# A change to a kernel

A Trainium2 kernel in Tile. Each change is traced through the code before it is run; then its result is given, and at the end why.

## The inputs

From the reference program:

~~~python
D_MODEL = 1024
BATCH = 1
SEQ = 1024
DEPTH = 1
DSW_GROUPS = ((128, 1), (512, 4), (2048, 16))
N_DSW_GROUPS = 3
DSW_HEADS_PER_GROUP = 4
DSW_HEAD_DIM = 64
DSW_BLOCK = 128
DSW_QKV_WIDTH = N_DSW_GROUPS * DSW_HEADS_PER_GROUP * DSW_HEAD_DIM
DSW_OUT_WIDTH = DSW_HEADS_PER_GROUP * DSW_HEAD_DIM
ROPE_THETA = 10000.0
GDN_HEADS = 8
GDN_HEAD_DIM = 128
GDN_WIDTH = GDN_HEADS * GDN_HEAD_DIM
GDN_CONV = 4
GDN_CHUNK = 64
D_FF = 2816
EPS = 1e-6
IN_WIDTHS = (DSW_QKV_WIDTH, DSW_QKV_WIDTH, DSW_QKV_WIDTH,
             3 * GDN_WIDTH,
             GDN_HEADS, GDN_HEADS,
             GDN_WIDTH,
             D_MODEL, D_MODEL)
D_IN = sum(IN_WIDTHS)
kernel_name = "hybrid_dilated_swa_gated_deltanet_macaron"
_drawn_inputs = setup_inputs
def setup_inputs(seed: int = 0) -> dict:
    key = jax.random.key(seed)
    ks = jax.random.split(key, 20)
    f32 = jnp.float32
    def nrm(k, shape, fan_in):
        return jax.random.normal(k, shape, f32) * (fan_in ** -0.5)
    def gain(k, shape):
        return 1.0 + 0.01 * jax.random.normal(k, shape, f32)
    dt = jnp.exp(jax.random.uniform(ks[9], (DEPTH, GDN_HEADS), f32, np.log(1e-3), np.log(1e-1)))
    return {
        "x": jax.random.normal(ks[0], (BATCH, SEQ, D_MODEL), f32),
        "ffn1_norm": gain(ks[1], (DEPTH, D_MODEL)),
        "ffn1_w_gate": nrm(ks[2], (DEPTH, D_MODEL, D_FF), D_MODEL),
        "ffn1_w_up": nrm(ks[3], (DEPTH, D_MODEL, D_FF), D_MODEL),
        "ffn1_w_down": nrm(ks[4], (DEPTH, D_FF, D_MODEL), D_FF),
        "mix_norm": gain(ks[5], (DEPTH, D_MODEL)),
        "w_in": nrm(ks[6], (DEPTH, D_MODEL, D_IN), D_MODEL),
        "gdn_conv_w": nrm(ks[7], (DEPTH, GDN_CONV, 3 * GDN_WIDTH), GDN_CONV),
        "gdn_a_log": jnp.log(jax.random.uniform(ks[8], (DEPTH, GDN_HEADS), f32, 1.0, 16.0)),
        "gdn_dt_bias": dt + jnp.log(-jnp.expm1(-dt)),
        "gdn_out_norm": gain(ks[10], (DEPTH, GDN_HEAD_DIM)),
        "w_branch_a": nrm(ks[11], (DEPTH, DSW_OUT_WIDTH, D_MODEL), DSW_OUT_WIDTH),
        "w_branch_b": nrm(ks[12], (DEPTH, GDN_WIDTH, D_MODEL), GDN_WIDTH),
        "w_out": nrm(ks[13], (DEPTH, D_MODEL, D_MODEL), D_MODEL),
        "ffn2_norm": gain(ks[14], (DEPTH, D_MODEL)),
        "ffn2_w_gate": nrm(ks[15], (DEPTH, D_MODEL, D_FF), D_MODEL),
        "ffn2_w_up": nrm(ks[16], (DEPTH, D_MODEL, D_FF), D_MODEL),
        "ffn2_w_down": nrm(ks[17], (DEPTH, D_FF, D_MODEL), D_FF),
        "final_norm": gain(ks[18], (D_MODEL,)),
    }
def setup_inputs(seed=0):
    import zlib
    import numpy as np
    out = dict(_drawn_inputs(seed))
    spreads = {}
    factors = {'ffn1_norm': 8.0,
     'mix_norm': 8.0,
     'gdn_out_norm': 8.0,
     'ffn2_norm': 8.0,
     'final_norm': 5.804}
    for name, (base, spread) in spreads.items():
        noise = np.random.default_rng([zlib.crc32(name.encode()), seed]).standard_normal(out[name].shape)
        drawn = base * np.exp(spread * noise) if base else spread * noise
        out[name] = __import__('jax').numpy.asarray(drawn.astype(out[name].dtype))
    for name, factor in factors.items():
        out[name] = (out[name] * factor).astype(out[name].dtype)
    return out
~~~

## The kernel

This version passes the check below. Parts that the changes do not touch are left out, as marked.

~~~python
from contextlib import ExitStack, contextmanager
import numpy as np
import concourse.bass as bass
import concourse.tile as tile
from concourse import mybir
F32 = mybir.dt.float32
F32R = mybir.dt.float32r
I32 = mybir.dt.int32
AF = mybir.ActivationFunctionType
ALU = mybir.AluOpType
AX = mybir.AxisListType
P = 128
T = 1024
D = 1024
DFF = 2816
KT = D // P
NT = T // P
EPS = 1e-6
# ... lines 19 to 27 left out
def const_arrays():
# ... lines 29 to 43 left out
    ident = np.eye(P, dtype=np.float32)
# ... lines 45 to 47 left out
    masks = np.concatenate([ident, incl, strict, unit.reshape(P, 256), band, pair], 1)
    return {"rope": np.ascontiguousarray(rope), "masks": np.ascontiguousarray(masks)}
class Kern:
    pass
class Quarters:
    def __init__(self):
        self.q = {}
    def __getitem__(self, idx):
        _, k, c = idx
        kk = k if isinstance(k, int) else slice(k.start % 4, (k.stop - 1) % 4 + 1)
# ... lines 58 to 61 left out
def new_h(C, th):
    for n, h in (("H", C.hH), ("L", C.hL)):
# ... lines 64 to 75 left out
TILES = {"ka": 9, "xp": 2, "U": 2, "Tm": 1, "vb": 1, "g": 1}
def t4(C, tag, dt=F32):
    return C.mx.tile([P, T + (32 if tag == "Tm" else 4)], dt, name=tag, tag=tag, bufs=TILES[tag])
def t4c(C, tag, dt=F32):
    return t4(C, tag, dt)[:, :T].rearrange("p (c t) -> p c t", t=P)
def rsqrt_cols(C, ssq, scale, eps, n, tag):
# ... lines 82 to 89 left out
    for _ in range(3):
# ... lines 91 to 94 left out
def load_w(C, *parts):
    nc = C.nc
    raw = C.wp.tile([P, 2048], F32, name="fraw", tag="fraw", bufs=2)
# ... lines 98 to 105 left out
def proj(C, wk, a, tag, kt=KT, xs=None):
    nc = C.nc
    ps = psum(C, tag)
    c = slice(a * 512, a * 512 + 512)
    for k in range(kt):
        h, l = wk(k)
        xh, xl = xs[k] if xs else (C.hH[:, k, c], C.hL[:, k, c])
        for i, (x, w) in enumerate(((xh, h), (xl, h), (xh, l))):
# ... lines 114 to 118 left out
def load_gain(C, g):
    gB = C.tp.tile([P, D + 96], F32, name="gB", tag="gB", bufs=1)[:, :D]
    C.nc.sync.dma_start(gB, bass.AP(tensor=g.tensor, offset=g.offset, ap=[[0, P], [1, D]]))
    return gB
def row(C, pool, name, tag, bufs):
    if pool is C.fx:
        tag, bufs = "big", 12
    return pool.tile([P, D], F32, name=name, tag=tag, bufs=bufs)
def rstd(C, x_t, pool):
    sq = row(C, pool, "sq", "sq", 1)
    ssq = C.tp.tile([P, 1], F32, name="ssq", tag="ssq", bufs=4)
    C.nc.scalar.activation(sq, x_t, AF.Square, accum_out=ssq)
    return rsqrt_cols(C, ssq, 1.0 / D, EPS, 1, "rn")[0]
def make_h(C, x_t, t, gB, pool, bufs):
    nc = C.nc
    xs = row(C, pool, "xg", "xg", bufs)
    r = rstd(C, x_t, pool)
    nc.vector.scalar_tensor_tensor(xs, x_t, r, gB, op0=ALU.mult, op1=ALU.mult)
    def turn():
        for q in range(2):
            ps = psum(C, "tA")
            for f in range(4):
                nc.tensor.transpose(ps[:, f * P:f * P + P], xs[:, (q * 4 + f) * P:(q * 4 + f) * P + P], C.ident)
            v = ps.rearrange("p (f t) -> p f t", t=P)
            split_to(C, C.hH[:, q * 4:q * 4 + 4, t * P:t * P + P], C.hL[:, q * 4:q * 4 + 4, t * P:t * P + P], v)
    return turn
def ff_split(C, src, n=512):
# ... lines 146 to 149 left out
    if len(src.shape) == 3:
        h, l = [v.rearrange("p (k n) -> p k n", n=src.shape[2]) for v in (h, l)]
# ... lines 152 to 154 left out
def ff_rings(C):
    for name, n, dt, bufs in (("fH", 512, F32R, 9), ("fL", 512, F32R, 9), ("fraw", 2048, F32, 2)):
        C.wp.tile([P, n], dt, name=name, tag=name, bufs=bufs)
def ff_raw(C, src, b):
    raw = C.wp.tile([P, 2048], F32, name="fraw", tag="fraw", bufs=2)
    v = raw[:, :src.shape[1] * b].rearrange("p (a b) -> p a b", b=b)
# ... lines 161 to 167 left out
def ff_sums(C, p, a11, a12, a21, a22):
    tt = C.nc.vector.tensor_tensor
    s1, s2, s3 = [ff_e(C) for _ in range(3)]
# ... lines 171 to 180 left out
def ff_plain(C, W, a, n=512, f0=0):
    nc = C.nc
    acc = [(psum(C, "mm"), psum(C, "tC")) for _ in W]
    for n0 in range(0, 512, n):
        for wpair, pair in zip(W, acc):
            for halves, ps in zip(wpair, pair):
                c = slice(a * 512 + n0, a * 512 + n0 + n)
                for k in range(KT):
                    H, L = [v[:, k % 4 * P:k % 4 * P + P] for v in halves[k // 4]]
                    for i, (x, w) in enumerate(((C.hH, H), (C.hL, H), (C.hH, L))):
                        nc.tensor.matmul(ps[:, n0:n0 + n], w, x[:, k, c], start=k == 0 and i == 0, stop=k == KT - 1 and i == 2)
    res = []
    for j, (pg, pu) in enumerate(acc):
# ... lines 194 to 198 left out
        elif f0 + j == 1:
            ff_keep(C, 4, 0, sg)
        res.append(sg)
    return res
def ff_blocks(C):
    nc = C.nc
    T1, T2, T3 = [[] for _ in range(3)]
    for i, T in ((2, T2), (1, T1), (3, T3)):
        for q in range(2):
            h, l = [C.fx.tile([P, 2, 512], F32R, name=f"t{i}{n}", tag="big", bufs=12) for n in "HL"]
            T += [(h[:, k], l[:, k]) for k in range(2)]
    hH, hL = C.hH, C.hL
    lo, hi = slice(0, 512), slice(512, 1024)
    B11, B21, B22, B12 = [[(hH[:, k0 + k, ts], hL[:, k0 + k, ts]) for k in range(4)]
                          for k0, ts in ((0, lo), (4, lo), (4, hi), (0, hi))]
    keep = []
    def sums(ks):
        for k in ks:
            r = []
            for kk, ts in ((k, lo), (k, hi), (4 + k, lo), (4 + k, hi)):
                v = ff_e(C)
                nc.vector.tensor_tensor(out=v, in0=hH[:, kk, ts].bitcast(F32), in1=hL[:, kk, ts].bitcast(F32), op=ALU.add)
                r.append(v)
# ... lines 222 to 229 left out
            keep.append(r21)
    def last():
        for k, v in enumerate(keep):
            split_to(C, *B12[k], v)
    return {1: B11, 2: B21, 3: B22, 4: B12, 5: T1, 6: T2, 7: T3}, sums, last
# ... lines 235 to 237 left out
def ff_pair(C, wg, wu, f0, steps):
# ... lines 239 to 241 left out
    for w in (wg, wu):
        raw = ff_raw(C, cols(w, f0 * P, 256), 256)
        A.append([raw[:, q * 4:q * 4 + 4, m * P:m * P + P] for m in (0, 1) for q in (0, 1)])
    left = [{}, {}]
    s3 = [None, None]
    def prepare(n, i):
        a11, a12, a21, a22 = A[i]
        if n == 1:
            left[i][1] = ff_split(C, a11)
        elif n == 6:
# ... lines 252 to 255 left out
            left[i][6] = ff_split(C, a11)
        elif n == 5:
            left[i][5] = ff_split(C, a21)
        elif n == 7:
            left[i][7] = ff_split(C, s3[i])
        elif n == 2:
            left[i][2] = ff_split(C, a12)
        elif n == 4:
            left[i][4] = ff_split(C, a22)
        else:
            tt(out=a12, in0=a12, in1=a11, op=ALU.subtract)
            left[i][3] = ff_split(C, a12)
# ... lines 268 to 271 left out
    return weights, ff_products(C, f0, left, steps)
def ff_products(C, f0, left, steps):
    nc = C.nc
    tt = nc.vector.tensor_tensor
    early = steps is FIRST
# ... lines 277 to 279 left out
    ready = []
    def made(n, v):
        if n:
            ff_keep(C, n, p, v)
        ready.append(v)
        if len(ready) == 4:
            ff_sums(C, p, g11[0], p1[0], u2[0], u3[0])
    act = nc.scalar.activation
    def run(B, chosen):
        for n, b, opens in chosen:
            for i in (0, 1):
# ... lines 291 to 293 left out
                H, L = left[i][n]
                for k in range(4):
                    xH, xL = B[n][k]
                    h, l = [v[:, k * P:k * P + P] for v in (H, L)]
                    for q, (x, w) in enumerate(((xH, h), (xL, h), (xH, l))):
# ... lines 299 to 303 left out
                elif n == 6:
# ... lines 305 to 308 left out
                elif n == 7:
# ... lines 310 to 317 left out
                elif n == 2:
                    if i == 0:
                        g11.append(ff_e(C))
# ... lines 321 to 324 left out
                elif n == 4:
# ... lines 326 to 331 left out
                elif n == (5 if early else 3):
# ... lines 333 to 339 left out
def ff_hidden(C, wg, wu, first, pre, begin):
    if begin:
        ff_plain(C, first, 0, 256)
    B, sums, last = ff_blocks(C)
    sums(range(3))
    a2 = []
    for f, pair in enumerate(first):
        a2 += ff_plain(C, [pair], 1, f0=f)
    a1 = [ff_e(C) for _ in range(2)]
# ... lines 349 to 356 left out
    last()
    products(B, FIRST[3:])
    for f0 in range(4, NF, 2):
        weights, products = ff_pair(C, wg, wu, f0, STEPS)
        weights([n for n, _, _ in STEPS])
# ... lines 362 to 371 left out
HOMES = ((0, 0, 3, 4, "H00", 0), (0, 0, 7, 4, "L00", 0),
         (0, 0, 0, 3, "H10", 0), (1, 1, 0, 1, "H10", 3), (0, 1, 0, 4, "H01", 0), (1, 1, 1, 4, "L10", 0),
         (0, 1, 4, 4, "L01", 0), (1, 1, 5, 4, "L11", 0), (0, 1, 8, 3, "H11", 0), (1, 1, 9, 1, "H11", 3))
class Down:
    def __init__(self, C, wd):
        self.C = C
        self.wd = wd.rearrange("(p o k) n -> o k p n", o=2, k=P)
        self.lefts = {}
        self.raws = {}
        self.home = {}
        self.quarters = {}
        self.ops = []
    def left(self, n, p, tag="e"):
        if (n, p) not in self.lefts:
            v = ff_e(self.C, "hid", F32R, tag)
# ... lines 387 to 389 left out
    def src(self, i, j, p0, n):
        return self.wd[i][:, p0:p0 + n, j * 512:j * 512 + 512]
    def stream(self, i, j, p0, n):
        raw = ff_raw(self.C, self.src(i, j, p0, n), 512)
        for k in range(n):
            self.raws[i, j, p0 + k] = raw[:, k]
    def start(self, stage):
        if stage:
            self.load_home(0)
            for p in range(3, 6):
                self.left(1, p)
            self.load_home(1)
            return
        for p in range(3):
            self.left(1, p, "s3")
        self.stream(0, 0, 0, 3)
    def load_home(self, g):
        i, j, p0, n, name, k0 = HOMES[g]
# ... lines 408 to 410 left out
        self.C.nc.sync.dma_start(v, self.src(i, j, p0, n))
        for k in range(n):
            self.home[i, j, p0 + k] = v[:, k]
    def right(self, n, p):
        C = self.C
        tt = C.nc.vector.tensor_tensor
        b11, b12, b22 = [self.home.get((i, j, p)) for i, j in ((0, 0), (0, 1), (1, 1))]
        if b22 is None and n in (6, 5, 3):
            self.stream(1, 1, p, 1)
            b22 = self.raws.pop((1, 1, p))
        if n == 1:
            v = self.raws.pop((0, 0, p)) if p < 3 else b11
        elif n == 2:
            v = self.low(p)
        elif n == 6:
# ... lines 426 to 428 left out
        elif n == 7:
            v = b12
        elif n == 5:
            tt(out=b12, in0=b22, in1=b11, op=ALU.subtract)
            v = b12
        elif n == 3:
# ... lines 435 to 438 left out
    def low(self, p):
        if p % 4 == 0:
            self.stream(1, 0, p, min(4, NPAIR - p))
        return self.raws.pop((1, 0, p))
# ... lines 443 to 445 left out
    def operands(self, n, p):
        C = self.C
        v = self.left(n, p)
# ... lines 449 to 452 left out
    def mms(self, ps, ops, p, j):
        (xh, xl), (h, l) = ops
        m = slice(j * P, j * P + P)
        for i, (x, w) in enumerate(((xh, h), (xh, l), (xl, h))):
            self.C.nc.tensor.matmul(ps, x[:, m], w, start=p == 0 and i == 0, stop=p == NPAIR - 1 and i == 2)
    def prepare(self, upto):
        while len(self.ops) <= min(upto, len(ORDER) * NPAIR - 1):
            i = len(self.ops)
            self.ops.append(self.operands(ORDER[i // NPAIR], i % NPAIR))
    def product(self, idx, evict, outer=0, side=None):
        ps = [psum(self.C, tag) for tag in DOWN_BANKS[idx % 2]]
        i0 = idx * NPAIR
        for p in range(NPAIR - outer):
            if side is not None:
                side(p)
# ... lines 468 to 476 left out
def ff_down(C, x_dram, D_, done, mid=None):
    nc = C.nc
    acc = [None] * NT
    def part(t, n):
        if acc[t] is None:
            acc[t] = row(C, C.fx, "acc", None, None)
        return acc[t][:, n * 512:n * 512 + 512]
    def add(out, ps, base):
        nc.vector.scalar_tensor_tensor(out, ps, 0.5, base, op0=ALU.mult, op1=ALU.add)
    def e1(j, ps):
        nc.scalar.mul(part(j, 1), ps, 0.5)
    def e2(j, ps):
        add(part(j, 0), ps, part(j, 1))
    def e6(j, ps):
        add(part(j, 1), ps, part(j, 1))
    def e7(j, ps):
        add(part(4 + j, 0), ps, part(j, 1))
    def e5(j, ps):
        add(part(4 + j, 1), ps, part(4 + j, 0))
        add(part(j, 1), ps, part(j, 1))
    def residual(t):
        xt = row(C, C.fx, "xt", None, None)
        nc.sync.dma_start(xt, x_dram[t * P:t * P + P])
        nc.vector.tensor_tensor(out=acc[t], in0=acc[t], in1=xt, op=ALU.add)
    def e3(j, ps):
        add(part(j, 1), ps, part(j, 1))
        done(j, acc[j])
        acc[j] = None
    def e4(j, ps):
        add(part(4 + j, 0), ps, part(4 + j, 0))
# ... lines 507 to 511 left out
    def side(p):
# ... lines 513 to 515 left out
    D_.product(0, e1, side=homes)
# ... lines 517 to 520 left out
    D_.product(5, e3, side=side)
    D_.product(6, e4, LAST, mid)
def consts(C, I):
    nc = C.nc
    C.ident = C.cp.tile([P, P + 336], F32, name="ident")[:, :P]
    nc.sync.dma_start(C.ident, I["masks"][:, 0:P])
    C.magic = C.cp.tile([P, 16], I32, name="magic")
    nc.vector.memset(C.magic, 0x5f3759df + 1)
def seq_tokens(t, rows, b, prev=False):
    return t[rows, (b - 1 if prev else b) * P:(b + 1) * P]
def values(C, I, w_in, g):
    nc = C.nc
    n = 256
    W = []
    with band(C, "bulk"):
        for k0 in (0, 4):
            halves = load_w(C, (lambda r: r[:, :4 * n].rearrange("p (k n) -> p k n", n=n),
                                cols(w_in, C_VA + g * 256, 256)[:, k0:k0 + 4, :]))
            W += [[v[:, i * n:i * n + n] for v in pair] for pair in halves for i in range(2)]
        for b in range(NT):
            ps = psum(C, "mm")
            for k in range(KT):
                for i, (h, w) in enumerate(((C.hH, 0), (C.hH, 1), (C.hL, 0))):
                    nc.tensor.matmul(ps[:, :n], h[:, k, b * P:b * P + P], W[k][w],
                                     start=k == 0 and i == 0, stop=k == KT - 1 and i == 2)
            v = C.at.tile([P, 256], F32, name="vs", tag="vs", bufs=2)
            nc.scalar.copy(v, ps[:, :256])
            nc.sync.dma_start(C.vd[g - 1][b * P:b * P + P, :], v)
        V = [None] * NT
        for q in range(2):
            Vt = t4(C, "ka")[:, :T].rearrange("p (b n) -> p b n", n=256)
            if g == 1:
                src = C.vd[0][q * 512:q * 512 + 512, :].rearrange("(i r) f -> i r f", r=4)
            else:
                src = C.vd[1].rearrange("(i r) f -> i r f", r=8)[:, q * 4:q * 4 + 4, :]
            nc.sync.dma_start(Vt, src)
            for r in range(4):
                V[2 * r + q if g == 1 else q * 4 + r] = Vt[:, r, :]
    return V
def decay_cols(C, I):
# ... lines 561 to 563 left out
        return C.mx.tile([P, NT, HEADS], dt, name=name)
# ... lines 565 to 571 left out
    for i, nm in enumerate(("gdn_dt_bias", "gdn_a_log")):
        src = I[nm]
        nc.sync.dma_start(prm[:, i, :], bass.AP(tensor=src.tensor, offset=src.offset, ap=[[0, P], [1, HEADS]]))
    C.beta = col("beta")
    raw = C.logit[:, :, 0:8]
# ... lines 577 to 585 left out
    nc.vector.tensor_tensor(out=u, in0=C.logit[:, :, 8:16], in1=prm[:, 0:1, :].to_broadcast([P, NT, HEADS]), op=ALU.add)
# ... lines 587 to 606 left out
    ps = psum(C, "tA")
    for i, m in enumerate((C.incl, C.strict, ones)):
# ... lines 609 to 614 left out
class First:
    def __init__(self, C, w_in):
        self.C = C
        self.w_in = w_in
        self.H, self.L = [C.fx.tile([P, KT, 272], F32R, name=n, tag=n, bufs=1) for n in ("vH", "vL")]
    def weights(self):
        C = self.C
        for q in range(2):
            raw = C.wp.tile([P, 2048], F32, name="fraw", tag="fraw", bufs=2)[:, :4 * 272].rearrange("p (k n) -> p k n", n=272)
            ks = slice(q * 4, q * 4 + 4)
# ... lines 625 to 627 left out
    def blocks(self, bs):
        C = self.C
        for b in bs:
            ps = psum(C, "tM")
            for k in range(KT):
                for i, (h, w) in enumerate(((C.hH, self.H), (C.hH, self.L), (C.hL, self.H))):
# ... lines 634 to 638 left out
def first_values(C):
    V = []
    with band(C, "att"):
        C.nc.sync.dma_start(C.logit, C.v0d[:, 256:272].rearrange("(b p) f -> p b f", p=P))
    with band(C, "bulk"):
        for q in range(2):
            Vt = t4(C, "ka")[:, :T].rearrange("p (b n) -> p b n", n=256)
# ... lines 646 to 648 left out
def rope_tile(C, w_in, c0, g):
    nc = C.nc
    raw, sw, out = t4(C, "xp")[:, :T], t4(C, "vb")[:, :T], t4(C, "ka")[:, :T]
# ... lines 652 to 656 left out
    with band(C, "att"):
# ... lines 658 to 663 left out
        elif g == 1:
# ... lines 665 to 672 left out
def attention_pair(C, w_in, g, hp, V):
# ... lines 674 to 676 left out
    with band(C, "att"):
        for b in range(NT):
            prev = (g == 0 and b > 0) or (g == 1 and b % 2 == 1)
            nk = 256 if prev else P
            mask = C.pair if g == 2 else (C.band if prev else C.band[:, P:])
            nj = nk // P
            o = C.at.tile([P, 132], F32, name="o", tag="o", bufs=3)
            nm = C.at.tile([P, 2], F32, name="nm", tag="nm", bufs=3)
            s = C.at.tile([P, 2, 256], F32, name="s", tag="s", bufs=3)
            ps = [psum(C, "tC") for _ in range(2)]
            for h in range(2):
                rows = slice(h * 64, h * 64 + 64)
                nc.tensor.matmul(ps[h][:, :nk], seq_tokens(q, rows, b), seq_tokens(k, rows, b, prev),
                                 start=True, stop=True)
            for h in range(2):
                nc.vector.tensor_tensor_reduce(s[:, h, :nk], ps[h][:, :nk], mask, 1.0, NEG, op0=ALU.add, op1=ALU.max,
# ... lines 693 to 698 left out
            for h in range(2):
                for j in range(nj):
                    c = (h * nj + j) * P
                    nc.tensor.transpose(pt[:, c:c + P], s[:, h, j * P:j * P + P], C.ident)
            pT = C.at.tile([P, 512], F32, name="pT", tag="pT", bufs=2)
            nc.vector.tensor_copy(pT[:, :2 * nk], pt[:, :2 * nk])
            po = psum(C, "tA")
            for h in range(2):
                for j in range(nj):
                    vb = b - 1 + j if prev else b
                    c = hp * P + h * 64
                    nc.tensor.matmul(po[:, h * 64:h * 64 + 64], pT[:, (h * nj + j) * P:(h * nj + j) * P + P],
                                     V[vb][:, c:c + 64], start=j == 0, stop=j == nj - 1)
# ... lines 712 to 715 left out
            elif g == 1:
# ... lines 717 to 721 left out
def combine(C):
    nc = C.nc
    for t in range(NT):
        oc = C.ms.tile([P, 792], F32, name="oc", tag="xs", bufs=2).rearrange("p (g q f) -> p g q f", g=3, q=2)
        for g in range(3):
            nc.sync.dma_start(oc[:, g], C.od[g][t * P:t * P + P])
        m, l = oc[:, :, :, 128:130], oc[:, :, :, 130:132]
# ... lines 729 to 741 left out
        for q in range(2):
            ov = oc[:, :, q, 0:128].rearrange("p g (h d) -> p g h d", d=64)
            nc.vector.tensor_tensor(out=ov, in0=ov, in1=e[:, :, q, :].unsqueeze(3).to_broadcast([P, 3, 2, 64]), op=ALU.mult)
        yv = y.rearrange("p (q f) -> p q f", q=2)
        nc.vector.tensor_tensor(out=yv, in0=oc[:, 0, :, 0:128], in1=oc[:, 1, :, 0:128], op=ALU.add)
        nc.vector.tensor_tensor(out=yv, in0=yv, in1=oc[:, 2, :, 0:128], op=ALU.add)
        ps = psum(C, "tA")
        for f in range(2):
            nc.tensor.transpose(ps[:, f * P:f * P + P], y[:, f * P:f * P + P], C.ident)
# ... lines 751 to 764 left out
    xp = t4(C, "xp")
# ... lines 766 to 781 left out
def ssq_tokens(C, src, kd, out):
    nc = C.nc
    for q in range(2):
        ps = psum(C, "tA")
        for c in range(4):
            nc.tensor.transpose(ps[:, c * P:c * P + P], src[:, q * 4 + c, :], C.ident)
# ... lines 788 to 791 left out
        if kd is not None:
            nc.scalar.copy(kd[:, q * 4:q * 4 + 4, :], v)
def gdn_segments(C, h):
    nc = C.nc
    segs = []
    for q in range(2):
        sg = C.ms.tile([P, 2, 4, P], F32R, name="seg", tag="xs", bufs=2)
        for i, gx in enumerate((C.gH, C.gL)):
            nc.vector.tensor_tensor(out=sg[:, i], in0=C.incl.unsqueeze(1).to_broadcast([P, 4, P]),
                                    in1=gx[:, q * 4:q * 4 + 4, h].bitcast(F32).unsqueeze(2).to_broadcast([P, 4, P]), op=ALU.mult)
        segs.append(sg)
    return segs
def gdn_decay(C, segs):
    nc = C.nc
    Dm = C.tp.tile([P, D + 96], F32, name="Dm", tag="gB", bufs=1)[:, :D].rearrange("p (c t) -> p c t", t=P)
    for q, sg in enumerate(segs):
        ps = psum(C, "tA")
# ... lines 809 to 812 left out
        nc.gpsimd.affine_select(out=d, in_=d, pattern=[[0, 4], [1, P]], compare_op=ALU.is_ge, fill=0.0,
                                base=0, channel_multiplier=-1)
    return Dm
def gdn_inverse_blocks(C, N, h):
    nc = C.nc
    nb, ud = C.nbd[h % 2], C.ud[h % 2]
    for b in range(4):
        dst = bass.AP(tensor=nb.tensor, offset=nb.offset + b * 8192, ap=[[32, 32], [1024, 8], [1, 32]])
        nc.sync.dma_start(dst, N[b * 32:b * 32 + 32, :, b * 32:b * 32 + 32])
    M = t4(C, "Tm")
    for g in range(4):
        nc.sync.dma_start(M[g * 32:g * 32 + 32, :T], nb)
    nc.vector.memset(M[:, 0:T:33], 1.0)
# ... lines 826 to 843 left out
    for g in range(4):
        dst = bass.AP(tensor=ud.tensor, offset=ud.offset + g * 32, ap=[[1024, 32], [128, 8], [1, 32]])
        nc.sync.dma_start(dst, Tx[g * 32:g * 32 + 32])
    Um = t4c(C, "U")
    nc.gpsimd.memset(Um, 0.0)
    for b in range(4):
        src = bass.AP(tensor=ud.tensor, offset=ud.offset + b * 8192, ap=[[32, 32], [1024, 8], [1, 32]])
        nc.sync.dma_start(Um[b * 32:b * 32 + 32, :, b * 32:b * 32 + 32], src)
    Tm = t4c(C, "Tm")
    nc.vector.transpose(Tm.rearrange("p c t -> p (c t)"), Um.rearrange("p c t -> p (c t)"))
    return Tm, Um
def gdn_merge(C, N, Tm, Um):
    nc = C.nc
    def rows(ps, n):
        return ps[:, :4 * n].rearrange("p (c t) -> p c t", t=n)
    half = (slice(0, 4), slice(4, 8))
    quads = [(slice(b, b + 32), slice(b + 32, b + 64)) for b in (0, 64)]
    ps = psum(C, "tM")
    W = C.gd.tile([P, NT, 32], F32, name="W", tag="W", bufs=2)
    for lo, hi in quads:
        for c in range(NT):
            nc.tensor.matmul(ps[hi, c * 32:c * 32 + 32], N[lo, c, hi], Tm[lo, c, lo], start=True, stop=True)
        nc.vector.tensor_copy(W[hi], ps[hi, :256].rearrange("p (c t) -> p c t", t=32))
    ps = psum(C, "tM")
    for lo, hi in quads:
        for c in range(NT):
            nc.tensor.matmul(ps[hi, c * 32:c * 32 + 32], Um[hi, c, hi], W[hi, c, :], start=True, stop=True)
        nc.vector.tensor_copy(Tm[hi, :, lo], ps[hi, :256].rearrange("p (c t) -> p c t", t=32))
        nc.vector.transpose(Um[lo, :, hi], Tm[hi, :, lo])
    Ws = []
    for q in range(2):
        ps = psum(C, "tM")
        for c in range(4):
            nc.tensor.matmul(ps[64:, c * 64:c * 64 + 64], N[:64, q * 4 + c, 64:], Tm[:64, q * 4 + c, :64], start=True, stop=True)
        W = C.gd.tile([P, 4, 64], F32, name="W", tag="W", bufs=2)
        nc.vector.tensor_copy(W[64:], rows(ps, 64)[64:])
        Ws.append(W)
    for q in range(2):
        ps = psum(C, "tM")
        for c in range(4):
            nc.tensor.matmul(ps[:64, c * 64:c * 64 + 64], Ws[q][64:, c, :], Um[64:, q * 4 + c, 64:], start=True, stop=True)
        nc.scalar.copy(Um[:64, half[q], 64:], rows(ps, 64)[:64])
class Head:
    pass
def gdn_keys(C, w_in, h, Dm):
# ... lines 889 to 891 left out
    with band(C, f"h{h}"):
        ssq = C.gd.tile([P, 16], F32, name="gssq", tag="gssq", bufs=2)
        X.k = t4c(C, "ka")
        gdn_conv(C, w_in, C_KB + h * P, 8 + h, X.k)
        X.kd = t4c(C, "ka")
        ssq_tokens(C, X.k, X.kd, ssq[:, 0:8])
        X.q = t4c(C, "ka")
# ... lines 899 to 910 left out
        X.N, X.A = t4c(C, "ka"), t4c(C, "ka")
# ... lines 912 to 923 left out
def gdn_inverse(C, X):
    with band(C, f"h{X.h}"):
        Tm, X.U = gdn_inverse_blocks(C, X.N, X.h)
        gdn_merge(C, X.N, Tm, X.U)
def gdn_values(C, w_in, X):
    nc = C.nc
    h = X.h
    with band(C, f"h{h}"):
        vT = C.ms.tile([P, NT, P], F32, name="vT", tag="xs", bufs=2)
        gdn_conv(C, w_in, C_VB + h * P, 16 + h, vT)
        X.vb = t4c(C, "vb")
        for q in range(2):
            ps = psum(C, "tA")
            for c in range(4):
                nc.tensor.transpose(ps[:, c * P:c * P + P], vT[:, q * 4 + c, :], C.ident)
            nc.vector.tensor_tensor(out=X.vb[:, q * 4:q * 4 + 4, :], in0=ps.rearrange("p (c t) -> p c t", t=P),
                                    in1=X.nk[:, q * 4:q * 4 + 4].unsqueeze(2).to_broadcast([P, 4, P]), op=ALU.mult)
def gdn_gate(C, w_in, X):
    nc = C.nc
    h = X.h
    with band(C, "bulk"):
        W = load_w2(C, cols(w_in, C_GG + h * P))
        X.g = t4(C, "g")[:, :T]
# ... lines 947 to 949 left out
def gdn_scan(C, X):
# ... lines 951 to 954 left out
    with band(C, f"h{h}"):
        S = None
        o = X.vb
        for c in range(NT):
            if S is None:
                R = X.vb[:, c, :]
            else:
# ... lines 962 to 964 left out
                nc.vector.scalar_tensor_tensor(R, pk[:, :P], C.neG[:, c, h:h + 1], X.vb[:, c, :], op0=ALU.mult, op1=ALU.add)
# ... lines 966 to 970 left out
            nc.tensor.matmul(pv[:, :P], X.U[:, c, :], R, start=True, stop=True)
            v2 = sc("v2")
            nc.vector.tensor_copy(v2, pv[:, :P])
            if c < NT - 1:
# ... lines 975 to 977 left out
                if S is None:
# ... lines 979 to 983 left out
            if S is None:
# ... lines 985 to 996 left out
        ro, _ = rsqrt_cols(C, so2[:, 0], 1.0 / P, EPS, NT, "ro")
        nc.vector.tensor_tensor(out=ro, in0=ro, in1=X.so, op=ALU.mult)
        nc.vector.tensor_tensor(out=o, in0=o, in1=ro.unsqueeze(2).to_broadcast([P, NT, P]), op=ALU.mult)
        for q in range(2):
            ps = psum(C, "tC")
            for c in range(4):
                nc.tensor.transpose(ps[:, c * P:c * P + P], o[:, q * 4 + c, :], C.ident)
            sl = slice(q * 512, q * 512 + 512)
            nc.vector.scalar_tensor_tensor(X.g[:, sl], ps, C.gon, X.g[:, sl], op0=ALU.mult, op1=ALU.mult)
        nc.sync.dma_start(C.ybd[h], X.g)
def gdn_consts(C, I):
    nc = C.nc
    m = C.mx.tile([P, 896], F32, name="masks")
    nc.sync.dma_start(m, I["masks"][:, P:P + 896])
# ... lines 1011 to 1016 left out
    raw = C.ms.tile([P, D], F32, name="xs", tag="xs", bufs=2)
    src = I["gdn_conv_w"]
    nc.sync.dma_start(raw[:96, :P], bass.AP(tensor=src.tensor, offset=src.offset, ap=[[P, 96], [1, P]]))
    ps = psum(C, "tA")
    nc.tensor.transpose(ps[:, :96], raw[:96, :P], C.ident[:96, :96])
# ... lines 1022 to 1025 left out
    nc.sync.dma_start(C.gon, bass.AP(tensor=src.tensor, offset=src.offset, ap=[[1, P], [1, 1]]))
def mixer(C, tc, I):
    nc = C.nc
    w_in = I["w_in"]
    base = tc.cur_priority
    C.bands = {"att": base, "bulk": base + 400000}
    for h in range(HEADS):
        C.bands[f"h{h}"] = base + 100000 + 20000 * h
    gates = [(C_GA + f * P, C.sgad[f]) for f in range(8)] + [(C_GB + f * P, C.sgbd[f]) for f in range(8)]
    def fill(n):
        for _ in range(n):
            if gates:
                gate_tile(C, w_in, *gates.pop(0))
# ... lines 1039 to 1044 left out
    with tc.tile_pool(name="mx", bufs=1, reuse_waits="tile") as C.mx:
        C.logit = C.mx.tile([P, NT, 16], F32, name="logit")
        with band(C, "att"):
            gdn_consts(C, I)
            rope = [t4(C, tag)[:, :T] for tag in ("U", "Tm")]
            for i in range(2):
                nc.sync.dma_start(rope[i], I["rope"][:, i * T:i * T + T])
            C.cosT, C.sinT = rope
        with tc.tile_pool(name="at", bufs=1, reuse_waits="tile") as C.at:
            n = 0
            for g in range(3):
                V = values(C, I, w_in, g) if g else first_values(C)
# ... lines 1057 to 1063 left out
        with tc.tile_pool(name="gd", bufs=1, reuse_waits="tile") as C.gd:
# ... lines 1065 to 1069 left out
            for h in range(HEADS):
# ... lines 1071 to 1077 left out
                if Y is not None:
# ... lines 1079 to 1081 left out
    tc.cur_priority = base + 800000
FILL = ((0, 0, 0, 0, 0, 2), (1, 1, 1, 1, 1, 1, 2))
def merge_out(C, tc, I, gB2):
    nc = C.nc
    late = []
    def load(name):
        return C.fx.tile([P, T], F32, name=name, tag="ld", bufs=2)
    ya = {}
    for a in (0, 1):
        v = load("yal").rearrange("p (k t) -> p k t", k=2)
# ... lines 1092 to 1095 left out
    x2 = [row(C, C.fx, "x2", None, None) for _ in range(NT)]
    def branch_a(f, a):
        return x2[a * 4 + f // 2][:, f % 2 * 512:f % 2 * 512 + 512]
    for f in range(8):
        if f % 4 == 0:
            W = load_w(C, (lambda r: r[:, :T].rearrange("p (k n) -> p k n", k=2),
# ... lines 1102 to 1105 left out
        yb = row(C, C.fx, "ybl", None, None)
        nc.sync.dma_start(yb, C.ybd[f])
        for ts in (slice(0, 512), slice(512, 1024)):
            split_to(C, C.hH[:, f, ts], C.hL[:, f, ts], yb[:, ts])
    del ya, v, yb, W
    for a in (0, 1):
        ts = slice(a * 512, a * 512 + 512)
        m = []
        for f in range(8):
# ... lines 1115 to 1117 left out
            sg = load("sgl").rearrange("p (k t) -> p k t", k=2)
# ... lines 1119 to 1125 left out
            m.append((ff_e(C, "mH", F32R), ff_e(C, "mL", F32R, "s3" if f > 4 else "e")))
# ... lines 1127 to 1130 left out
        for nh in (0, 1):
# ... lines 1132 to 1135 left out
            for t in range(4):
                ps = psum(C, "tC" if t % 2 else "mm")
                c = slice(t * P, t * P + P)
                seq = [(m[k][x], k, w) for k in range(8) for x, w in ((0, 0), (0, 1), (1, 0))]
                for i, (mx, k, w) in enumerate(seq):
                    nc.tensor.matmul(ps, mx[:, c], W[k][w], start=i == 0, stop=i == len(seq) - 1)
                xt = x2[a * 4 + t]
                xs = xt[:, nh * 512:nh * 512 + 512]
                nc.vector.tensor_tensor(out=xs, in0=xs, in1=ps, op=ALU.add)
                if nh == 1:
                    nc.sync.dma_start(C.x2d[(a * 4 + t) * P:(a * 4 + t) * P + P, :], xt)
                    late.append(make_h(C, xt, a * 4 + t, gB2, C.fx, 3))
                    x2[a * 4 + t] = None
                    if len(late) > 2:
                        late.pop(0)()
        del m, seq, mx, xt, xs
    W = list(zip(*[ff_tiles(C, I[w], 0) for w in ("ffn2_w_gate", "ffn2_w_up")]))
    for f in range(2):
        ff_plain(C, [W[f]], 0, f0=f)
    for turn in late:
        turn()
    return W
def open_pools(C, tc, st):
    C.nc = tc.nc
    C.tc = tc
    C.fx = None
    C.cp = st.enter_context(tc.tile_pool(name="cp", bufs=1))
    C.hp = st.enter_context(tc.tile_pool(name="hp", bufs=1, reuse_waits="tile"))
    C.tp = st.enter_context(tc.tile_pool(name="tp", bufs=2))
    C.pp = st.enter_context(tc.tile_pool(name="pp", bufs=1, space=bass.MemoryType.PSUM))
    C.dp = st.enter_context(tc.tile_pool(name="dp", bufs=1, space=bass.MemoryType.DRAM))
    C.hH, C.hL = Quarters(), Quarters()
    for th in (0, 1):
        new_h(C, th)
    C.x1d = C.dp.tile([T, D], F32, name="x1d")
    C.x2d = C.dp.tile([T, D], F32, name="x2d")
    C.hd = {n: [C.dp.tile([P, 512], F32, name=f"hd{n}x{p}") for p in range(NPAIR)] for n in range(1, 8)}
    C.od = [C.dp.tile([T, 2, 132], F32, name=f"od{g}") for g in range(3)]
    C.vd = [C.dp.tile([T, 256], F32, name=f"vd{g}") for g in (1, 2)]
    C.v0d = C.dp.tile([T, 272], F32, name="v0d")
    C.yad = C.dp.tile([P, 2, T], F32, name="yad")
    C.sgad = [C.dp.tile([P, T], F32, name=f"sgad{f}") for f in range(8)]
    C.sgbd = [C.dp.tile([P, T], F32, name=f"sgbd{f}") for f in range(8)]
    C.ybd = [C.dp.tile([P, T], F32, name=f"ybd{f}") for f in range(8)]
    C.nbd = [C.dp.tile([32, 1024], F32, name=f"nbd{f}") for f in range(2)]
    C.ud = [C.dp.tile([32, 1024], F32, name=f"ud{f}") for f in range(2)]
def layer(tc, I, out):
    C = Kern()
    nc = tc.nc
    def pool(name):
        return tc.tile_pool(name=name, bufs=1, reuse_waits="tile")
    with ExitStack() as st:
        open_pools(C, tc, st)
        C.wp = st.enter_context(pool("wp"))
        ff_rings(C)
        with pool("s1") as sp:
            xs = [sp.tile([P, D], F32, name="xin", tag="xin", bufs=8) for _ in range(NT)]
            nc.sync.dma_start(xs[0], I["x"][0:P])
            gB = load_gain(C, I["ffn1_norm"])
            consts(C, I)
            for t in range(NT):
                if t:
                    nc.sync.dma_start(xs[t], I["x"][t * P:t * P + P])
                make_h(C, xs[t], t, gB, sp, 8)()
                if t == 1:
                    W = [ff_tiles(C, I[w], 0) for w in ("ffn1_w_gate", "ffn1_w_up")]
        with pool("fx") as C.fx:
            down = Down(C, I["ffn1_w_down"])
            ff_hidden(C, I["ffn1_w_gate"], I["ffn1_w_up"], list(zip(*W)), down.start, True)
            gm = load_gain(C, I["mix_norm"])
            late = []
            first = First(C, I["w_in"])
            def done1(t, x):
                nc.sync.dma_start(C.x1d[t * P:t * P + P, :], x)
                if t % 4 == 0:
                    new_h(C, t // 4)
                late.append(make_h(C, x, t, gm, C.fx, 3))
            def mid(p):
                if p == 0:
                    first.weights()
                if p >= 3:
                    late.pop(0)()
            ff_down(C, I["x"], down, done1, mid)
            first.blocks(range(4))
            for turn in late:
                turn()
            first.blocks(range(4, NT))
        C.fx = None
        with pool("ms") as C.ms:
            mixer(C, tc, I)
        with pool("fx2") as C.fx:
            gB2 = load_gain(C, I["ffn2_norm"])
            first = merge_out(C, tc, I, gB2)
            down = Down(C, I["ffn2_w_down"])
            ff_hidden(C, I["ffn2_w_gate"], I["ffn2_w_up"], first, down.start, False)
            del first
            gF = load_gain(C, I["final_norm"])
            def done2(t, x):
                y = row(C, C.fx, "y", None, None)
                r = rstd(C, x, C.fx)
                for h in (slice(0, 512), slice(512, 1024)):
                    nc.vector.scalar_tensor_tensor(y[:, h], x[:, h], r, gF[:, h], op0=ALU.mult, op1=ALU.mult)
                    nc.sync.dma_start(out[t * P:t * P + P, h], y[:, h])
            ff_down(C, C.x2d, down, done2)
# ... lines 1240 to 1260 stand in the diff
~~~

## The check

Each version is built for the chip and then run in the instruction-level simulator with its race detector on. The run must end, and the outputs must be finite and agree with the reference within bounds. A version can fail by a data race, a semaphore race, a deadlock, NaN or inf, wrong values, a read of memory that it has not written, or a refusal by the build. The simulator fills memory that was never written with NaN and refuses most reads of bytes that still belong to an earlier tile. Tile gives a tile its slot at its first write; tiles of one tag take their slots in the order in which the code first writes them, while other ready work may be reordered; a deadlock over slots is found when the kernel is built. The race detector takes semaphore waits and drains, with what follows from them, as order. Queue order serves between TensorE's matmuls and transposes, except in the row-tile case below; on another engine it does not order a compute instruction's write after an earlier compute instruction's read, whatever the distance. It also counts as data races, when nothing orders them, two engines on one PSUM bank and 32-partition quadrant, reads included; two matmuls from different row tiles of one tiling mode into one bank and quadrant; and two Pool instructions in which different Q7 cores both read or both write the same 16 partitions, the cores being counted from each operand's start partition. A wait on an engine's compute instruction covers its earlier compute instructions. Most reads of SBUF or PSUM bytes last written under another tensor's name are refused, padding included.

## Change 1, to the kernel above

~~~diff
--- before.py
+++ after.py
@@ -1240,21 +1240,279 @@
 _INS = ["x", "ffn1_norm", "ffn1_w_gate", "ffn1_w_up", "ffn1_w_down", "mix_norm", "w_in", "gdn_conv_w",
         "gdn_a_log", "gdn_dt_bias", "gdn_out_norm", "w_branch_a", "w_branch_b", "w_out",
         "ffn2_norm", "ffn2_w_gate", "ffn2_w_up", "ffn2_w_down", "final_norm"]
+QUEUES = ("PE", "DVE", "Activation", "Pool", "SP")
+KINDS = ("Matmult", "TensorTensor", "TensorCopy", "TensorScalarPtr", "DMACopy", "Activation", "TensorReduce", "ISA",
+         "Memset", "StreamTranspose", "TensorScalarAffineSelect", "Reciprocal")
+SIZES = {"float32": 4, "float32r": 4, "int32": 4, "uint16": 2, "bfloat16": 2, "uint8": 1}
+LANDING = {"fraw": 3800, "hH": 6300, "hL": 6300, "hid": 2400, "xin": 6700, "xt": 3900, "x": 3300, "sgl": 3500, "ybl": 5000,
+           "yal": 5400, "ka": 5000, "Tm": 2900, "U": 2000, "logit": 5500, "masks": 3200, "gB": 4500, "ident": 4900,
+           "nbd": 1250, "ud": 1350, "vb": 1750, "oc": 2000, "xd": 2300, "g": 4900}
+def stem(name):
+    return name.rstrip("0123456789").rstrip("_").rstrip("0123456789") if name[-1].isdigit() else name
+class Program:
+    def __init__(self, prog):
+        self.place = {}
+        for f in prog["functions"]:
+            for a in f["allocations"]:
+                for m in a.get("memorylocations", ()):
+                    kind, addr, bank, dims = m["type"], m.get("addr", 0), m.get("bank", 0), m["dims"]
+                    row = dims[-1]
+                    w0 = (bank * 2048 + addr if kind == bass.MemoryType.PSUM else addr) // 4
+                    self.place[m["name"]] = (kind, addr, m.get("base", 0), bank, (row + 3) // 4, w0, dims[0], row * dims[0] // 64 + 1)
+        self.ins = [i for f in prog["functions"] for b in f["blocks"] for i in b["instructions"]
+                    if i["engine"] in QUEUES and i["outs"] and i["opcode"] in KINDS]
+        self.queue = [QUEUES.index(i["engine"]) for i in self.ins]
+        self.dma = [i["opcode"] == "DMACopy" for i in self.ins]
+    def words(self, a):
+        kind, addr, base, bank = self.place[a["memref"]][:4]
+        size = SIZES[a["dtype"]]
+        row = a["ap"][0][0]
+        dims = a["ap"] if kind == bass.MemoryType.DRAM else a["ap"][1:]
+        p0 = 0 if kind == bass.MemoryType.DRAM or not row else a["offset"] // row
+        idx = np.array([a["offset"] - p0 * row if kind != bass.MemoryType.DRAM else a["offset"]])
+        for s, n in dims:
+            idx = (idx[:, None] + s * np.arange(n)[None, :]).ravel()
+        if kind == bass.MemoryType.DRAM:
+            return a["memref"], None, idx * size // 64
+        p0 += base
+        at = addr if kind == "SB" else bank * 2048 + addr
+        return kind, slice(p0 // 32, (p0 + a["ap"][0][1] + 31) // 32), (at + idx * size) // 4
+    def depends(self, pools):
+        last, reads = {}, {}
+        def turn(k):
+            return int(self.ins[k]["name"].split("-")[-1])
+        order = sorted(range(len(self.ins)), key=turn)
+        users, spot = {}, [None] * len(self.ins)
+        for k in order:
+            i = self.ins[k]
+            spot[k] = [(a["memref"],) + self.words(a) + (w,) for w, side in ((False, "ins"), (True, "outs"))
+                       for a in i[side] if a["kind"] == "physical_ap"]
+            for s in spot[k]:
+                u = users.setdefault(s[0], [])
+                if not u or u[-1] != k:
+                    u.append(k)
+        full = [set() for _ in self.ins]
+        after = [set() for _ in self.ins]
+        for k in order:
+            for name, _, g, w, wr in spot[k]:
+                if name not in last:
+                    last[name] = np.full((1 if g is None else 4, self.place[name][7 if g is None else 4]), -1, np.int32)
+                    reads[name] = []
+                at = w if g is None else np.array([0]) if self.place[name][0] == bass.MemoryType.PSUM else w - self.place[name][5]
+                part = slice(0, 1) if g is None else g
+                full[k].update(np.unique(last[name][part][:, at]).tolist())
+                if wr:
+                    mask = np.zeros(last[name].shape[1], bool)
+                    mask[at] = True
+                    for r, rp, ra in reads[name]:
+                        if r not in full[k] and rp.start < part.stop and part.start < rp.stop and mask[ra].any():
+                            full[k].add(r)
+            for name, _, g, w, wr in spot[k]:
+                at = w if g is None else np.array([0]) if self.place[name][0] == bass.MemoryType.PSUM else w - self.place[name][5]
+                part = slice(0, 1) if g is None else g
+                if wr:
+                    last[name][part, at] = k
+                else:
+                    reads[name].append((k, part, at))
+        rings = {}
+        for op, pool, tiles in pools:
+            if op == "alloc":
+                for name, tag in tiles:
+                    rings.setdefault(tag, []).append(name)
+        for names in rings.values():
+            names = sorted((n for n in names if n in users), key=lambda n: turn(users[n][0]))
+            for a, b in zip(names, names[1:]):
+                after[users[b][0]].add(users[a][0])
+        tiles = sorted((n for n in users if self.place[n][0] != bass.MemoryType.DRAM), key=lambda n: turn(users[n][0]))
+        own = {"SB": np.full((4, 60000), -1, np.int32), "PSUM": np.full((4, 4096), -1, np.int32)}
+        for t, name in enumerate(tiles):
+            kind, addr, base, bank, n, w0, p, _ = self.place[name]
+            g = slice(base // 32, (base + p + 31) // 32)
+            old = set(np.unique(own[kind][g, w0:w0 + n]).tolist()) - {-1}
+            own[kind][g, w0:w0 + n] = t
+            f = users[name][0]
+            for o in old:
+                full[f].update(users[tiles[o]])
+            for k in users[name][1:]:
+                after[k].add(f)
+            if kind == bass.MemoryType.PSUM:
+                for q in range(len(QUEUES)):
+                    mine = [k for k in users[name] if self.queue[k] == q]
+                    for a, b in zip(mine, mine[1:]):
+                        after[b].add(a)
+        for k in range(len(self.ins)):
+            full[k] -= {-1, k}
+            after[k] -= full[k] | {-1, k}
+        gone = []
+        for op, pool, tiles in pools:
+            tiles = [n for n, _ in tiles if n in users and self.place[n][0] == "SB"]
+            if not tiles:
+                continue
+            lo, hi = min(self.place[n][5] for n in tiles), max(self.place[n][5] + self.place[n][4] for n in tiles)
+            mine = {k for n in tiles for k in users[n]}
+            if op != "alloc":
+                gone.append((lo, hi, mine))
+                continue
+            for a, b, old in gone:
+                if a < hi and lo < b and old - mine:
+                    full.append(set())
+                    after.append(old - mine)
+                    for k in mine - old:
+                        after[k].add(len(full) - 1)
+        return full, after
+    def cost(self, k):
+        i = self.ins[k]
+        o = i["outs"][0]
+        aps = [a for a in i["ins"] if a["kind"] == "physical_ap"]
+        if self.dma[k]:
+            rows = o["ap"][0][1]
+            issue = 320 if len(o["ap"]) < 3 and len(aps[0]["ap"]) < 3 else 400
+            if self.place[o["memref"]][0] == bass.MemoryType.DRAM:
+                issue += 120 if len(o["ap"]) > 2 else 0
+            name = stem(o["memref"])
+            for n in sorted(LANDING, key=len, reverse=True):
+                if name.startswith(n):
+                    return issue, issue + LANDING[n]
+            return issue, issue + 1650
+        n = 1
+        for _, c in (aps[0] if i["opcode"] == "TensorReduce" else o)["ap"][1:]:
+            n *= c
+        q = self.queue[k]
+        if q == 0:
+            if aps[0]["dtype"] == "float32r":
+                t = (n + 32) / 2.4
+            elif i.get("is_transpose"):
+                t = n / 128 * 109
+            else:
+                t = 2 * (n + 6) / 2.4
+            return t, t + 190
+        ps = any(self.place[a["memref"]][0] == bass.MemoryType.PSUM for a in aps)
+        if q == 1:
+            t = 150 + 1.04 * n
+            if len(aps) > 2:
+                t += 55
+            if i["opcode"] == "ISA":
+                t = 82 if n == 1 else t
+            elif any(a["ap"][-1][0] not in (0, 1) for a in aps) and i["opcode"] == "TensorTensor":
+                t += 0.9 * n
+        elif q == 2:
+            t = (160 if ps else 195) + 0.84 * n
+            if len(aps) > 1:
+                t += 95
+            if len(i["outs"]) > 1:
+                t += 90
+        else:
+            t = 100 + 0.9 * n + (80 if i["opcode"] == "TensorScalarAffineSelect" else 0)
+        return t, t
+def hop(a, b):
+    return 0 if a == b else 100 if 3 in (a, b) else 55 if b == 0 else 36
+_seq = []
+def arrange(prog, pools):
+    import heapq
+    p = Program(prog)
+    full, after = p.depends(pools)
+    n, m = len(p.ins), len(full)
+    cost = [p.cost(k) for k in range(n)]
+    kids = [[] for _ in range(m)]
+    left = [len(full[k]) + len(after[k]) for k in range(m)]
+    for k in range(m):
+        for d in full[k]:
+            kids[d].append((k, True))
+        for d in after[k]:
+            kids[d].append((k, False))
+    rank, todo = [0.0] * m, [len(c) for c in kids]
+    stack = [k for k in range(m) if not todo[k]]
+    while stack:
+        k = stack.pop()
+        rank[k] = cost[k][1] if k < n else 0.0
+        for c, whole in kids[k]:
+            rank[k] = max(rank[k], rank[c] + (cost[k][1] + hop(p.queue[k], p.queue[c]) if whole else 0))
+        for d in list(full[k]) + list(after[k]):
+            todo[d] -= 1
+            if not todo[d]:
+                stack.append(d)
+    ready = [0.0] * m
+    later, now = [[] for _ in QUEUES], [[] for _ in QUEUES]
+    for k in range(n):
+        if not left[k]:
+            heapq.heappush(later[p.queue[k]], (0.0, k))
+    clock = [0.0] * len(QUEUES)
+    order = [[] for _ in QUEUES]
+    for _ in range(n):
+        best = None
+        for q in range(len(QUEUES)):
+            while later[q] and later[q][0][0] <= clock[q]:
+                k = heapq.heappop(later[q])[1]
+                heapq.heappush(now[q], (-rank[k], k))
+            if now[q]:
+                t = clock[q]
+            elif later[q]:
+                t = later[q][0][0]
+            else:
+                continue
+            if best is None or t < best[0]:
+                best = (t, q)
+        t, q = best
+        if now[q]:
+            k = heapq.heappop(now[q])[1]
+        else:
+            k = heapq.heappop(later[q])[1]
+        order[q].append(p.ins[k]["name"])
+        _seq.append(p.ins[k]["name"])
+        clock[q] = t + cost[k][0]
+        todo = [(c, w, k) for c, w in kids[k]]
+        while todo:
+            c, whole, d = todo.pop()
+            left[c] -= 1
+            if c >= n or d >= n:
+                at = t
+            elif not whole:
+                at = clock[q] if p.queue[c] == q else t
+            elif p.queue[c] == q and not p.dma[k]:
+                at = clock[q]
+            else:
+                at = t + cost[k][1] + hop(q, p.queue[c])
+            ready[c] = max(ready[c], at)
+            if left[c]:
+                continue
+            if c >= n:
+                todo += [(e, w, c) for e, w in kids[c]]
+            else:
+                heapq.heappush(later[p.queue[c]], (ready[c], c))
+    return order
+def build(arrays, order=()):
+    import concourse.bacc as _bacc
+    nc = _bacc.Bacc("TRN2", target_bir_lowering=False, num_devices=1, dynamic_dma_scratch_size=2048)
+    aps = {}
+    for name, a in arrays.items():
+        aps[name] = nc.dram_tensor(f"in_{name}_dram", a.shape, mybir.dt.from_np(a.dtype), kind="ExternalInput").ap()
+    out = nc.dram_tensor("out_0_dram", (1, T, D), F32, kind="ExternalOutput").ap()
+    pools = []
+    with tile.TileContext(nc) as tc:
+        layer(tc, aps, out[0])
+        traced = {i.name: i for i in nc.cur_bb.bb.instructions}
+        for i in traced.values():
+            if i.opcode == "TilePoolBoundary":
+                tiles = {p: t for _, p, t in pools}.get(i.bass_pool_name) or [(t.name, t.tag) for t in i.bass_pool_tiles]
+                pools.append((str(i.op), i.bass_pool_name, tiles))
+        info = mybir.DependencyInfo(mybir.DependencyClass.NoSync, mybir.DependencyReason.DATA)
+        for names in order:
+            names = [n for n in names if n in traced]
+            for a, b in zip(names, names[1:]):
+                tc.add_manual_dep(traced[b], a, info, reason="order")
+    return nc, pools
 def kernel(**inputs):
-    import concourse.bacc as _bacc
+    import json
     from concourse.bass_utils import run_bass_kernel_spmd as _run
-    nc = _bacc.Bacc("TRN2", target_bir_lowering=False, num_devices=1, dynamic_dma_scratch_size=2048)
-    arrays, aps = {}, {}
+    arrays = {}
     for name in _INS:
         a = np.ascontiguousarray(inputs[name])
         if name != "final_norm":
             a = a[0]
         arrays[name] = np.ascontiguousarray(a)
     arrays.update(const_arrays())
-    for name, a in arrays.items():
-        aps[name] = nc.dram_tensor(f"in_{name}_dram", a.shape, mybir.dt.from_np(a.dtype), kind="ExternalInput").ap()
-    out = nc.dram_tensor("out_0_dram", (1, T, D), F32, kind="ExternalOutput").ap()
-    with tile.TileContext(nc) as tc:
-        layer(tc, aps, out[0])
+    first, pools = build(arrays)
+    first.finalize()
+    nc, _ = build(arrays, arrange(json.loads(first.to_json_bytes()), pools))
     r = _run(nc, [{f"in_{n}_dram": a for n, a in arrays.items()}], core_ids=[0])
     return r.results[0]["out_0_dram"]
~~~

### Trace

1. The diff, in order.
- New tables `QUEUES`, `KINDS`, `SIZES`, `LANDING` and the helper `stem`: host-side only.
- `Program`: parses the JSON of a first build; `place` holds address, bank and size per memory location; `words` turns an access pattern into word indices; `depends` returns the sets `full` and `after`; `cost` estimates times.
- `arrange`: list-schedules the instructions and returns one name list per engine queue.
- `build`: the old body of `kernel`, plus collection of `TilePoolBoundary` records and `tc.add_manual_dep(traced[b], a, info, reason="order")` as NoSync edges between neighbours in each list.
- `kernel`: builds once, calls `first.finalize()`, computes the order, builds again with the edges, runs the second build.
- `layer`, pool tags, `bufs`, PSUM tags, shapes and engine operands are untouched.

2. Do the device's data accesses change? No instruction is added or removed, and no operand changes. The added edges have class `NoSync`, so they add order without removing any tracked dependency. Tile still generates every semaphore in the second build from tile access history. Space is the same set of pools and tags. What remains open is a host exception, a cycle at build time, and an order-sensitive engine state.

3. Direction of the edges. For `order[q] = [n0, n1, n2, ...]`, `zip(names, names[1:])` gives (a, b) = (n0, n1), (n1, n2), and so on. The call passes the instruction `traced[b]` and the name `a`, which fits the form (instruction, name, info, reason). Read as "b depends on a", it yields n0 before n1. The builder's reading of the argument order is not among the printed lines, so no finding rests on it.

4. Is `order` one linear extension of `full` and `after`? Each trip of `for _ in range(n)` pops one k whose `left[k]` has reached 0 and appends it to `order[q]` and `_seq`. A child enters `later` only at `if left[c]: continue` falling through. So `_seq` is a total order that respects every modelled edge, and the five lists are its projections. A cycle in the second build needs a real constraint that the model lacks and that `_seq` reverses.

5. Can the loop stall on the host? If the model had a cycle, `best` stays `None` and `t, q = best` raises. Edges in `full` from data go from lower `turn` to higher, since `last` and `reads` are filled while walking `order = sorted(..., key=turn)`. Slot edges `full[f].update(users[tiles[o]])` point from all users of the earlier tile to the first user of the later one. These can run backward in `turn`, but they held in the first build, which scheduled, provided tiles on one address are ranked correctly by first `turn`. Within a tag first writes follow code order, so the ranking holds. Across pools, a pool's tiles are written after the earlier pool closes in the code.

6. Virtual nodes. For a pool opened over a closed one (`fx` over `s1`, `ms` over `fx`, `gd` over `at`, `fx2` over `ms`), `full.append(set())` and `after.append(old - mine)` make node m ≥ n. Its children are linked by `after[k].add(len(full) - 1)`, so `whole` is False. In the rank line, `cost[k][1] + hop(...) if whole else 0` then never indexes `cost` or `p.queue` with m. In the release loop `if c >= n or d >= n: at = t` comes before any `p.queue[c]`. `old - mine` is non-empty by the `if`, so no virtual node starts with `left` 0 and gets skipped. The indexing closes.

7. Sizes in `depends`. `own["SB"]` has 60000 words a quadrant; the Trainium skill's page "SBUF — State Buffer" gives 224 KiB a partition, 57344 words, inside it. `own["PSUM"]` has 4096 words; bank 7 starts at 7·2048/4 = 3584 and a 512-word tile ends at 4096. For DRAM, `x1d` is 1024 rows of 4096 bytes: the last element gives 1048575·4 // 64 = 65535, below the size 65537 if `dims[-1]` counts bytes, as `(row + 3) // 4` assumes. The JSON's units are not printed. `SIZES` holds float32, float32r and int32, the dtypes in the printed code.

8. Data edges, traced on `make_h` with t = 0. `nc.sync.dma_start(xs[0], ...)` sets `last`; the `Square` activation and `scalar_tensor_tensor(xs, x_t, r, gB, ...)` read it and collect that writer in `full`. Partitions are rounded out to quadrants, DRAM to 64-byte blocks, and a PSUM tile to the single cell `np.array([0])`. All three over-approximate. With the 64-byte rounding `last` keeps only the latest writer, but that writer itself depends on the previous one, so the chain survives.

9. PSUM order. For `ff_plain`, 8·3 = 24 matmuls with `start=k == 0 and i == 0` write one tile; each is a write to cell 0, so they chain in code order. In `gdn_merge`, the writes to `ps[hi, ...]` for quadrants 1 and 3 do not overlap in `last`, but `after[b].add(a)` for `mine` chains all users of a PSUM tile on one queue in code order. Two engines reading one bank have no edge between them in the model; Tile serialises such a pair itself, and if it does so in code order while `_seq` reverses it, a cycle could arise. A printed case, `e5`, has both reads on VectorE; `split_to` is left out.

10. Slot order. `after[users[b][0]].add(users[a][0])` keeps first uses within a tag in code order, which is Tile's rule. Do the slots of build two match build one? For `big` with 12 slots, the model makes the first writer of each tile wait for all users of the tile that held its address in build one. Along `_seq`, at most 12 tiles of the tag are therefore live at any first write, and a free slot exists even if the address differs. `rings` is keyed by `tag` alone, so `fx` and `fx2` share a list for each tag that both use, such as `big`; that adds one forward edge per such tag between the two phases. This argument holds if a release follows the last user promptly; Tile's allocator is not printed.

11. Instructions outside the model. Those with an opcode not in `KINDS` or with no `outs` get no edge, and `names = [n for n in names if n in traced]` drops those created after tracing. The pairing of `tensor_tensor_reduce` with an accumulator read would be the order-sensitive state: the Trainium skill's page "VectorE: DVE Perf Modes" says that an op which also writes out its accumulator is two instructions. If both are traced they are separate nodes, joined in the model only by shared operands; if the second is made later, it follows its parent outside these edges. How the builder pairs them is not printed, so this stays a risk, not a finding.

12. Names across builds. Both builds run `layer` on a fresh `Bacc` with the same arrays; the edges are added after `traced` is taken, so the trace is the same sequence. If numbering were not reset, no name would match and the second build would carry no edges, which reproduces the passing schedule.

13. Weighing. No fault is certain on the printed lines. The possible ones, in order of meeting: a host exception while parsing the JSON, a build-time cycle from a constraint the model omits (steps 3, 9, 10), then split accumulator pairs. The riskiest new element is a forced queue order ahead of a slot release; `full[f].update(users[tiles[o]])`, with the ring and pool edges, closes it. The forecast is a pass, with deadlock at build as the main alternative.

Verdict before the run: it passes the check (chance of passing: 62 in 100).

### Result

The version deadlocked.

~~~text
DeadlockException: Deadlock detected!
Tile xp_14689 (needed by I-14700, InstMemset from kernel.py::768) is waiting for a slot of tag 'xp' (without tag= or offset=, a tile's tag is its name) of pool 'mx' (bufs=2); all of that tag's slots are held by xp_14357, xp_14595.
If the tiles on a line above must be live at the same time, raise bufs= for their tag or give some of them another tag.
  line 1516, in kernel: nc, _ = build(arrays, arrange(json.loads(first.to_json_bytes()), pools))
  line 1491, in build: with tile.TileContext(nc) as tc:
~~~

## Trying a fix

The message says that memset `I-14700` needs `xp_14689`, while `xp_14357` and `xp_14595` hold both slots of `xp`. `_seq` puts the users of the tile that held its address first, so an order that Tile keeps and `depends` lacks has likely closed a cycle. Step 9 touched the gap. Tile serialises two engines on one PSUM bank within a tensor, for this kernel's `[P, 512]` PSUM tiles whatever the quadrants. `depends` keys PSUM by quadrant, and its loop over `mine` chains each queue alone. In `gdn_merge` nothing holds the second quad's matmuls behind the first `tensor_copy(W[hi], ...)`. Once `_seq` reverses them, the queue edges of `add_manual_dep` can make that copy wait for PE work behind those matmuls. One repair is a chain over each PSUM tile's users; put in place of the `mine` loop, it covers every such tile, reader pairs included.

~~~diff
--- before.py
+++ after.py
@@ -1337,8 +1337,9 @@
                 after[k].add(f)
             if kind == bass.MemoryType.PSUM:
-                for q in range(len(QUEUES)):
-                    mine = [k for k in users[name] if self.queue[k] == q]
-                    for a, b in zip(mine, mine[1:]):
+                for a, b in zip(users[name], users[name][1:]):
+                    if self.queue[a] == self.queue[b]:
                         after[b].add(a)
+                    else:
+                        full[b].add(a)
         for k in range(len(self.ins)):
             full[k] -= {-1, k}
~~~

Every PSUM tile's users now keep code order across engines, which includes each two-engine pair that Tile serialises, so `_seq` can no longer reverse one. The first build obeyed those pairs, so the host model should stay free of cycles, and no space or count changes. The main risk is another constraint that the model lacks, such as coarser tracking of strided DRAM accesses or an opcode outside `KINDS`; either would show as a further deadlock. That leaves the outcome near even. Chance of passing: 52 in 100.

The patched version passed the check.

The run confirms that chaining each PSUM tile's users across engines cures the deadlock, for the check; the patched version was not run on a chip. It does not show that the `gdn_merge` pair alone closed the cycle, nor that chaining two readers was needed. The code around the memset at line 768 is left out, so the path from a reversed pair to the two holders of `xp` is not traced here. In the list that `arrange` returns, matmuls on another quadrant can no longer pass a pending copy of the same tile; Tile keeps that order anyway.

## Why change 1 failed

The deciding rule is the builder's: a forced queue order is sure to close no cycle only if the model behind it holds each order that Tile adds, by an edge or through other edges. The repair supports this; the message does not state it. In the passing kernel no queue order was forced. The Trainium skill's page "PSUM — Partial Sum Buffer" says different quadrants of a bank run clean, so Tile's order is stricter than the chip's.

On a chip. The build stops while the instructions are being ordered, so no program exists and nothing reaches a chip.

The trace in hindsight. Step 8 said of the rounding, "All three over-approximate." That holds against the bytes, but not against Tile's order on PSUM. The columns collapse to `np.array([0])`, but the rows stay `g`. So a tile on all quadrants has four cells, not the single cell that the step names, and this is finer than Tile's order by bank.

Step 9 reached the place: "the writes to `ps[hi, ...]` for quadrants 1 and 3 do not overlap in `last`". It closed the point with `after[b].add(a)` for `mine`. That loop filters on `self.queue[k] == q` and never joins VectorE to TensorE. The step's next sentence takes up two engines and names the way to a cycle, but only for two reads. It did not ask about the `tensor_copy` printed between the two groups in `for lo, hi in quads`. The test `rp.start < part.stop and part.start < rp.stop`, with slices (1, 2) and (3, 4), asks for 3 < 2, which is false, so there is no edge.

Step 4 stated the right condition for a cycle. Step 13 then ranked the slot release as the riskiest element and said that the slot, ring and pool edges close it. The message is a wait for a slot that is never freed, but the repair left those edges as they were and passed, so it does not show that they were at fault. Step 9's 24 holds for `n=512`; with `ff_plain(C, first, 0, 256)` one tile takes 48 matmuls, which chain in the same way.

To carry over. When a change forces per-engine order from its own dependency model, check that the model holds every order the builder adds, by an edge or through other edges. For each PSUM tile used by more than one engine, test the cross-engine pairs at bank granularity, such as a read between two groups of matmuls on different quadrants, or two reads.
